# A change to a kernel

A Trainium2 kernel in raw Bass. Each change is traced through the code before it is run; then its result is given, and at the end why.

## The inputs

From the reference program:

~~~python
D_MODEL = 1024
BATCH = 1
SEQ = 256
DEPTH = 1
HEAD_DIM = 64
N_HEADS_FOX = 8
N_HEADS_MOBA = 8
FOX_WIDTH = N_HEADS_FOX * HEAD_DIM
MOBA_WIDTH = N_HEADS_MOBA * HEAD_DIM
MIX_WIDTH = FOX_WIDTH + MOBA_WIDTH
IN_WIDTH = 3 * FOX_WIDTH + 3 * MOBA_WIDTH + N_HEADS_FOX
Q_BLOCK = 128
MOBA_BLOCK = 256
MOBA_TOPK = 3
MOBA_Q_CHUNK = 64
NUM_BUCKETS = 32
MAX_DISTANCE = 128
N_EXPERTS = 32
TOP_K = 4
D_EXPERT = D_MODEL
SWIGLU_LIMIT = 7.0
SWIGLU_ALPHA = 1.702
EXPERT_ROW_BLOCK = 128
RMS_EPS = 1e-6
DEPTH_2 = 2
GRID_W = 64
A_HEADS = 8
A_KV_HEADS = 2
A_GROUPS = A_HEADS // A_KV_HEADS
ROPE_THETA = 10000.0
POOL_WINDOWS = (2, 4, 8, 16)
POOL_GROUP = 128
POOL_WIDTH = POOL_GROUP * len(POOL_WINDOWS)
C_HEADS = 8
NA_ROWS = 8
NA_COLS = 16
A_Q = A_HEADS * HEAD_DIM
A_KV = A_KV_HEADS * HEAD_DIM
C_W = C_HEADS * HEAD_DIM
N_BRANCH = 3
BRANCH_WIDTH = 512
IN_WIDTHS = (A_Q, A_KV, A_KV, POOL_WIDTH, C_W, C_W, C_W, N_BRANCH * D_MODEL)
D_IN = sum(IN_WIDTHS)
D_FF = 2816
CONV_W = 3
def setup_inputs(seed=0):
    out = dict(first_inputs(seed))
    for name, value in second_inputs(seed + 1).items():
        if name != "x":
            out[name + "_2"] = value
    return out
def setup_inputs(seed=0):
    import zlib
    import numpy as np
    out = dict(_drawn_inputs(seed))
    spreads = {}
    factors = {'g_post_ffn': 2.857,
     'b_gate_up': 8.0,
     'b_down': 8.0,
     'qk_norm_q_2': 5.612,
     'qk_norm_k_2': 5.384,
     'conv_b_2': 5.023}
    for name, (base, spread) in spreads.items():
        noise = np.random.default_rng([zlib.crc32(name.encode()), seed]).standard_normal(out[name].shape)
        drawn = base * np.exp(spread * noise) if base else spread * noise
        out[name] = jnp.asarray(drawn.astype(out[name].dtype))
    for name, factor in factors.items():
        out[name] = (out[name] * factor).astype(out[name].dtype)
    return out
~~~

## The kernel

This version passes the check below. Parts that the changes do not touch are left out, as marked.

~~~python
import math
import concourse.bass as bass
import numpy as np
from concourse import mybir
from contextlib import ExitStack
F32 = mybir.dt.float32
F32R = mybir.dt.float32r
I32 = mybir.dt.int32
U32 = mybir.dt.uint32
ALU = mybir.AluOpType
ACT = mybir.ActivationFunctionType
AX_X = mybir.AxisListType.X
P = 128
T = 256
TT = T // P
# ... lines 16 to 18 left out
HEADS, DH = 8, 64
# ... lines 20 to 38 left out
LAYERS = 2
A_KV = 2
GRID_W, GRID_H = 64, T // 64
NA_ROWS, NA_COLS = 8, 16
RPB_ROW = 2 * NA_COLS - 1
RPB_HEAD = (2 * NA_ROWS - 1) * RPB_ROW
# ... lines 45 to 57 left out
def shape_tables():
# ... lines 59 to 65 left out
    col = np.arange(P) % GRID_W
    first = np.clip(col - NA_COLS // 2, 0, GRID_W - NA_COLS)
    key = np.arange(GRID_W)[None, :]
    inside = (key >= first[:, None]) & (key < first[:, None] + NA_COLS)
# ... lines 70 to 81 left out
    for st in range(TT):
        tok = st * P + np.arange(P)
        for pos in (tok // GRID_W, tok % GRID_W):
# ... lines 85 to 117 left out
def halves_slots():
# ... lines 119 to 123 left out
    for l in range(LAYERS):
# ... lines 125 to 159 left out
    def attention(self, s, after_scores, after=None):
        for tt in range(TT):
# ... lines 162 to 185 left out
def plan_first():
# ... lines 187 to 204 left out
    for l in range(LAYERS):
# ... lines 206 to 293 left out
        self.engine, self.semaphore, self.base, self.n = engine, semaphore, 0, 0
# ... lines 295 to 299 left out
        self.before, self.per_turn = (self.base + self.n if i is not None else 0), per_turn
# ... lines 301 to 304 left out
def build(nc, x_in, c_in, w_ada, b_ada, g_pre_mix, g_post_mix, w_in, b_forget, rel_bias, w_out, g_pre_ffn,
          g_post_ffn, w_router, b_router, w_gate_up, b_gate_up, w_down, b_down, norm_mix_pre, norm_mix_post,
          norm_ffn_pre, norm_ffn_post, w_in2, b_gate2, qk_q, qk_k, w_pool, pool_scale, rpb, w_branch, w_out2,
# ... lines 308 to 311 left out
    with ExitStack() as ctx:
        def sb(name, width, dt=F32, parts=P):
            return ctx.enter_context(nc.sbuf_tensor(name, [parts, width], dt))
        def sem(name):
            return ctx.enter_context(nc.semaphore(name))
# ... lines 317 to 404 left out
        slot_tables = little(2 * (BLOCKS + 1))
        slot_token, slot_gate = slot_tables[:, 0:BLOCKS + 1], slot_tables[:, BLOCKS + 1:]
        assert used[0] <= 2040, used
        at = [0]
        def moe(n, memory=qkv):
            a = at[0]
            at[0] += n
            return memory[:, a:a + n]
        xgT = moe(512).rearrange("p (b j s) -> p b j s", b=4, j=2)
        actT = moe(512).rearrange("p (b j s) -> p b j s", b=4, j=2)
        xrow, glu, lin, sig = (moe(512) for _ in range(4))
        bdown, staged_qkv = moe(D)[0:EXPERTS, :], moe(UNIT)
        assert at[0] <= 6144
        brows, act_row = glu, lin
        at[0] = 1280
        posT, gateT = (moe(T, mixT_t)[0:EXPERTS, :] for _ in range(2))
        onehot, sel = moe(BLOCKS + 1, mixT_t)[0:EXPERTS, :], by_tile(moe(TT * CAP, mixT_t))
        assert at[0] <= 2048
        at[0] = 4 * 512
        equal4, equalg = (moe(TT * TOPK * EXPERTS).rearrange("p (t k e) -> p t k e", t=TT, k=TOPK) for _ in range(2))
        begin_diag = moe(EXPERTS)[0:EXPERTS, :]
        at_slot = by_tile(moe(TT * EXPERTS))
        at4 = by_tile(moe(TT * TOPK))
        n_ranks = TT * TOPK
        slot4, block4 = (moe(n_ranks) for _ in range(2))
        done_e, begun_e = (moe(BLOCKS + 1)[0:EXPERTS, :] for _ in range(2))
        assert at[0] <= 6 * 512
        logits4 = moe(T)
        assert at[0] <= 6 * 512
        in_slot = qkv[:, 6 * 512:8 * 512].rearrange("p (r s) -> p r s", r=n_ranks)
        in_block = mixT_t[:, 0:n_ranks * 2 * (BLOCKS + 1)].rearrange("p (r b) -> p r b", r=n_ranks)
        staged_at = [probs_t[:, 0:UNIT], probs_t[:, UNIT:2 * UNIT], hT_t[:, :], const("bands"), staged_qkv, side[:, :]]
        assert len(staged_at) == STAGED and all(a.shape[1] == UNIT for a in staged_at)
        after_picks = table_at["picks"][0]
        assert table_at["causal"] == (after_picks + 512, 512)
        bias_halves = [consts_r[:, after_picks + 512 * i:after_picks + 512 * i + 512] for i in range(2)]
        y_halves = out_r[:, 0:2 * 512].rearrange("p (a n) -> p a n", a=2)
        selT = out_r[:, 1024:1024 + T]
        numbers, token, fold = const("numbers"), const("token"), const("fold")
        slots = numbers[:, 0:CAP]
        blocks, experts = numbers[:, 0:BLOCKS + 1], numbers[:, 0:EXPERTS]
        qk = qkv[:, 0:1280].rearrange("p (t n) -> p t n", t=TT)
        qTa, kTa, va2 = q4(1280), qkv[:, 2304:2816].rearrange("p (g t) -> p g t", g=A_KV), v2(2816, P)
        pu = vc = v2(3072)
        qTc, kTc = q4(4096), q4(5120)
        params = mixT_t[:, 0:LAYERS * 256].rearrange("p (l i n) -> p l i n", l=LAYERS, i=2)
        bias_l = scratch(2048, 4096).rearrange("p (t h k) -> p t h k", t=TT, h=HEADS)
        turned_l = scratch(6144, 4096).rearrange("p (h c q) -> p h c q", h=HEADS, c=TT)
        gqk = scratch(6400, 2 * DH).rearrange("p (i d) -> p i d", i=2)
        wpool = scratch(7040, 512).rearrange("p (g d) -> p g d", g=4)
        diffT = scratch(7552, 1024).rearrange("p (c t) -> p c t", c=4)
        qksq = scratch(8576, 1280).rearrange("p (t n) -> p t n", t=TT)
        rope1 = probs_t[:, 0:1280].rearrange("p (t n) -> p t n", t=TT)
        rope2 = probs_t[:, 1280:2560].rearrange("p (t n) -> p t n", t=TT)
        kdup = probs_t[:, 2560:3072].rearrange("p (t g c d) -> p t g c d", t=TT, g=A_KV, c=2)
        gpost2 = [side[:, 0:1024], side[:, 1024:2048]]
        gates = [qkv[:, 4096:6144], qkv[:, 0:2048], htok_t[:, :]]
        gates = [g.rearrange("p (c t) -> p c t", c=KC) for g in gates]
        merged = gates[0]
        gated_hi, low_1, low_2 = (a[:, :].rearrange("p (c t) -> p c t", t=T) for a in (gated_hi_t, gated_lo_t, gated_lo_rest_t))
        def gated_lo(c, n=None):
            part, at_ = (low_1, c) if c < FT - 12 else (low_2, c - (FT - 12))
            return part[:, at_, :] if n is None else part[:, at_:at_ + n, :]
        conv = [probs_t[:, 512 * i:512 * i + 512].rearrange("p (m t) -> p m t", m=2) for i in range(4)]
        up_rows = [htok_t[:, 512 * j:512 * j + 512].rearrange("p (t n) -> p t n", t=TT) for j in range(3)]
        hT_both = hT_both_t[:, :].rearrange("p (h k t) -> p h k t", h=2, k=KC)
        hT_lo, hT_hi = hT_both[:, 0, :, :], hT_both[:, 1, :, :]
        halves_of = [[split_t[:, (2 * i + j) * UNIT:(2 * i + j + 1) * UNIT] for j in range(2)] for i in range(HALVES)]
        halves_of.append([qkv_r[:, 2048 + j * UNIT:2048 + (j + 1) * UNIT] for j in range(2)])
        halves_of += [[ring_r[:, (a + j) * UNIT:(a + j + 1) * UNIT] for j in range(2)] for a in (7, 9)]
        mixT_hi = ring_r[:, 7 * UNIT:7 * UNIT + 12 * T].rearrange("p (c t) -> p c t", c=12)
        mixT_lo = gated_lo_rest_t[:, :].rearrange("p (c t) -> p c t", c=12)
        half_slot, half_owner = halves_slots()
        squared = [[probs_t[:, 1024 * (2 * tt + i):1024 * (2 * tt + i) + 1024] for i in range(2)] for tt in range(TT)]
        columns, next_columns = sb("columns", COLUMNS), sb("next_columns", COLUMNS)
        qkms, qkr = sb("qkms", TT * (HEADS + A_KV))[:, :], sb("qkr", TT * (HEADS + A_KV))[:, :]
        def columns_of(l):
            return (columns, next_columns)[l]
        def tap(l, first_column, f):
            return columns_of(l)[:, first_column + f:first_column + f + 1]
# ... lines 485 to 491 stand in the diff
        fox_in, vectors_in = sem("fox_in"), sem("vectors_in")
        cleared, cond_rows = sem("cleared"), sem("cond_rows")
        high_first, low_first, out_high, hT_whole = (sem(n) for n in ("high_first", "low_first", "out_high", "hT_whole"))
        landed = [sem(f"landed{s}") for s in range(RING + 4)]
        first_order, first_slot, first_turn, first_held = first_slots()
        landed_moe = [sem(f"landed_moe{s}") for s in range(MOE_UNITS)]
        landed_staged = [sem(f"landed_staged{s}") for s in range(STAGED)]
        bands_in, pick_ready = sem("bands_in"), sem("pick_ready")
        landed_l = [sem(f"landed_l{s}") for s in range(RING_L)]
        high_done, low_done, hT_high = (sem(n) for n in ("high_done", "low_done", "hT_high"))
        unit_done, tile_done = sem("unit_done"), sem("tile_done")
        unit_done_l, tile_done_l = sem("unit_done_l"), sem("tile_done_l")
        bank_free = [sem(f"bank_free{b}") for b in range(8)]
        bank_free_l = [sem(f"bank_free_l{b}") for b in range(8)]
        dve_own, act_own, pool_own = sem("dve_own"), sem("act_own"), sem("pool_own")
        negmax_ready, exp_done, prob_ready = (sem(n) for n in ("negmax_ready", "exp_done", "prob_ready"))
        squares, means, roots = sem("squares"), sem("means"), sem("roots")
        h_ready, fox_ready, scan_in, log_in = sem("h_ready"), sem("fox_ready"), sem("scan_in"), sem("log_in")
        table_out, rpb_out, table_in, x_mid = sem("table_out"), sem("rpb_out"), sem("table_in"), sem("x_mid")
        gates_in, gates_exp, route_ready = sem("gates_in"), sem("gates_exp"), sem("route_ready")
        bias_in = sem("bias_in")
        moe_used = [sem(f"moe_used{s}") for s in range(MOE_UNITS)]
        sel_ready, gathered, xrow_ready, xg_turned, xg_ready = (sem(n) for n in ("sel_ready", "gathered", "xrow_ready", "xg_turned", "xg_ready"))
        begins_ready, in_slot_ready, slots_filled, slots_ready, sums_clear = (
            sem(n) for n in ("begins_ready", "in_slot_ready", "slots_filled", "slots_ready", "sums_clear"))
        bias_high, bias_ready, y_high = sem("bias_high"), sem("bias_ready"), sem("y_high")
        clamped, sig_ready, act_ready, act_turned, actT_ready = (sem(n) for n in ("clamped", "sig_ready", "act_ready", "act_turned", "actT_ready"))
        y_ready, moe_done, tile_rows = sem("y_ready"), sem("moe_done"), sem("tile_rows")
        layer_in, params_in, gpost_in = sem("layer_in"), sem("params_in"), sem("gpost_in")
        bias_l_in, bias_masked = sem("bias_l_in"), sem("bias_masked")
        mixed_high, mixed_low, summed, low_copied, gated = (
            sem(n) for n in ("mixed_high", "mixed_low", "summed", "low_copied", "gated"))
# ... lines 524 to 530 stand in the diff
            def __init__(self):
                self.n = {}
            def __call__(self, s):
                self.n[id(s)] = self.n.get(id(s), 0) + 1
                return self.n[id(s)]
        def full(name):
            job = JF[name]
            return (unit_done if name in UNIT_TILES else tile_done), job[2]
        def full_l(name, l):
            job = JL[name]
            if name in UNIT_TILES_L:
                return unit_done_l, l * N_UNITS + job[2]
            return tile_done_l, l * N_TILES + job[2]
        def emptied(name):
            return bank_free[JF[name][0]], JF[name][1] + 1
        def emptied_l(name, l):
            b, use, _ = JL[name]
            return bank_free_l[b], l * layer.uses[b] + (use + 2)
        UNIT_TILES = {f"ada{r}" for r in range(3)} | set(IN1) | {f"mix{j}" for j in range(4)}
        UNIT_TILES_L = set(IN2) | {f"branch{u}{i}" for u in range(6) for i in range(2)}
        UNIT_TILES_L |= {f"{n}{j}" for n in ("mix", "down") for j in range(4)}
        UNIT_TILES_L |= set(UP_ROWS) | {n + part for n in IN2[11:] + UP_NAMES[3:] for part in "ab"}
        def up_part(bank, j, m):
            return bank(UP_NAMES[j])[:, m * T:m * T + T] if j < 3 else bank(UP_NAMES[j] + "ab"[m])[:, T:2 * T]
        def unit_at(slot):
            return ring[:, slot * UNIT:(slot + 1) * UNIT]
        def landed_unit(u, l):
            return landed_l[u % RING_L], l * (16 * N_UNITS // RING_L) + 16 * (u // RING_L + 1)
        def low_half_done(u, l):
            return low_done, l * len(SPLIT) + (SPLIT.index(u) + 1)
        def split_halves(u, l):
            return halves_of[half_slot[l, u]]
        def first_landed(u):
            return landed[first_slot[u]], 16 * first_turn[u]
        def first_unit(u):
            s = first_slot[u]
            return unit_at(s) if s < RING else (const("bands"), qkv[:, 0:UNIT], side[:, :], htok_t[:, :])[s - RING]
        def first_halves(u):
            n = SPLIT_1.index(u)
            high = MOE_UNITS - HALVES + n % HALVES if n < len(IN1) else MOE_UNITS - OUT_UNITS + n - len(IN1)
            return [ring_r[:, slot * UNIT:(slot + 1) * UNIT] for slot in (high, first_slot[u])]
        def rows_unit(slot):
            return unit_at(slot).rearrange("p (k n) -> p k n", k=2)
        @block.sync
        def _(sp):
            w_in_v = w_in[0].rearrange("(k p) n -> p k n", p=P)
            w_out_v = w_out[0].rearrange("(k p) n -> p k n", p=P)
            sources = [w_ada[0, P * k:P * k + P, 0:UNIT] for k in range(KC)]
            sources += [w_in_v[:, :, 256 * u:256 * u + 256] for u in range(len(IN1))]
            sources += [w_ada[0, P * k:P * k + P, UNIT:2 * UNIT] for k in range(KC)]
            ada2 = [w_ada[0, P * k:P * k + P, 2 * UNIT:3 * UNIT] for k in range(KC)]
            out_sources = [w_out_v[:, 2 * u:2 * u + 2, :] for u in range(OUT_UNITS)]
            sources += ada2[:KC // 2] + out_sources[:2] + ada2[KC // 2:] + out_sources[2:]
            for u in first_order:
                source = sources[u]
                if u == 4:
                    sp.dma_start(x, x_in[0].rearrange("(t p) d -> p t d", p=P)).then_inc(x_in_sem, 16)
                if first_held[u] is not None:
                    sp.wait_ge(unit_done, first_held[u] + 1)
                elif u == 26:
                    sp.wait_ge(unit_done, KC + len(IN1))
                elif u == 27:
                    sp.wait_ge(*full("ascore17"))
                elif u == 29:
                    sp.wait_ge(*full("h3"))
                shape = first_unit(u) if len(source.shape) == 2 else first_unit(u).rearrange(
                    "p (k n) -> p k n", k=source.shape[1])
                sp.dma_start(shape, source).then_inc(landed[first_slot[u]], 16)
            def hidden_rows(e):
                return w_gate_up[0, bass.ds(e, 1)].rearrange("e (k p) n -> (e p) k n", p=P)
            def load_staged(e, u):
                sp.dma_start(staged_at[u], hidden_rows(e)[:, u, :]).then_inc(landed_staged[u], 16)
            def load_unit(e, u):
                if u < KC:
                    sp.dma_start(unit_at(u), hidden_rows(e)[:, u, :]).then_inc(landed_moe[u], 16)
                else:
                    wdn = w_down[0, bass.ds(e, 1)].rearrange("e (v p c) n -> (e p) v (c n)", p=P, c=2)
                    sp.dma_start(unit_at(u), wdn[:, u - KC, :]).then_inc(landed_moe[u], 16)
            def blocks_before(e):
                return sp.value_load(lists[0:1, bass.ds(BLOCKS + e, 1)], min_val=1, max_val=BLOCKS)
# ... lines 611 to 655 left out
            for l in range(LAYERS):
# ... lines 657 to 668 left out
                for u, source in enumerate(order):
# ... lines 670 to 678 left out
                    sp.dma_start(unit_at(u % RING_L).rearrange("p (k n) -> p k n", k=source.shape[1]), source)\
                        .then_inc(landed_l[u % RING_L], 16)
            for tt in range(TT):
                sp.wait_ge(layer_in, TT * LAYERS + tt + 1)
                sp.dma_start(out[0, P * tt:P * tt + P, :], x[:, tt, :]).then_inc(out_done, 16)
            sp.wait_ge(out_done, 16 * TT)
        @block.tensor
        def _(pe):
# ... lines 687 to 894 left out
            pe.wait_ge(columns_in, 16 * LAYERS * COLUMNS_IN)
            for l in range(LAYERS):
# ... lines 897 to 1085 left out
            with pe.Fori(1, n_blocks) as i:
                e = pe.value_load(lists[0:1, bass.ds(i, 1)], min_val=0, max_val=EXPERTS - 1)
                rows_block(i, e, False)
            pe.wait_ge(bdown_in, 16)
# ... lines 1090 to 1092 left out
            for l in range(LAYERS):
# ... lines 1094 to 1166 left out
        def _(dve):
# ... lines 1168 to 1246 left out
            def shift(to):
                return lambda row, half: dve.tensor_copy(to[:, half], row)
            def gain(to, g):
                return lambda row, half: dve.scalar_tensor_tensor(out=to[:, half], in0=row, scalar=1.0,
                                                                  in1=g[:, half], op0=ALU.add, op1=ALU.mult)
            def gate(to, g):
                return lambda row, half: dve.tensor_tensor(to[:, half], row, g[:, half], ALU.mult)
# ... lines 1254 to 1294 left out
            for l, to in enumerate((columns, next_columns)):
                await_full(f"columns{l}")
                leave(dve.tensor_copy(to[:, :], bank(f"columns{l}")[:, 0:COLUMNS]), f"columns{l}")
# ... lines 1298 to 1450 left out
            with dve.Fori(0, n_blocks) as i:
                own.loop(i, 2)
                dve.wait_ge(gathered, i + 1)
                select(bass.ds(i + 1, 1))
# ... lines 1455 to 1464 left out
                dve.tensor_scalar(selT, numbers, 1.0, slot_token[:, bass.ds(i, 1)], ALU.add, ALU.is_equal)
                dve.wait_ge(y_high, i + 1)
                for half in range(2):
                    here, there = (slice(CAP * a, CAP * a + CAP) for a in (half, 1 - half))
                    last = dve.scalar_tensor_tensor(out=y_halves[there, half, :], in0=banks[6][here, :],
                                                    scalar=slot_gate[here, bass.ds(i, 1)],
# ... lines 1471 to 1527 left out
            for l in range(LAYERS):
# ... lines 1529 to 1601 left out
                dve.wait_ge(bias_masked, l + 1)
                keep_scores("c", lambda tt, h: bias_l[:, tt, h, :])
# ... lines 1604 to 1669 left out
        def _(act):
# ... lines 1671 to 1679 left out
            def copy(name, to, scale=1.0, width=512):
                await_full(name)
                source = bank(name)[0:to.shape[0], 0:width]
                if len(to.shape) == 3:
                    source = source.rearrange("p (a b) -> p a b", a=to.shape[1])
                leave(act.activation(to, source, ACT.Copy, scale=scale), name)
# ... lines 1686 to 1710 left out
            def squares_of(tt, sources):
                to = htok[:, tt, :] if state["l"] is None else squared[tt][0]
                for half in range(2):
                    act.activation(to[:, 512 * half:512 * half + 512], sources[half], ACT.Square, scale=D ** -0.5,
# ... lines 1715 to 1724 left out
            def pre_root(tt, signal):
                act.wait_ge(signal, seen(signal))
                to = qkv[:, 2048 + 1024 * tt:3072 + 1024 * tt] if state["l"] is None else squared[tt][1]
                own(act.activation(to, x[:, tt, :], ACT.Square, scale=D ** -0.5, accum_out=meansq[:, tt:tt + 1]))
                tile_root(tt)
            act.dma_start(crow, c_in[0].rearrange("(k p) -> k p", p=P)).then_inc(cond_in, 16)
# ... lines 1731 to 1733 left out
            act.dma_start(gpre_m, g_pre_mix[0].partition_broadcast(P)).then_inc(gpre_in, 16)
            act.wait_ge(cond_in, 16)
# ... lines 1736 to 1752 left out
            def projections(names, views):
                for n in names:
                    i = int(n[-1])
                    to = views[n[:-1]]
                    if n[0] == "v":
                        copy(n, to[:, :, 256 * i:256 * i + 256])
                    else:
                        copy(n, to[:, 2 * i:2 * i + 2, :], scale=QK_SCALE if n[0] == "q" else 1.0)
# ... lines 1761 to 1826 left out
            def rows_high(i):
                act.wait_ge(down_done, i + 1)
                for half in range(2):
                    here = slice(CAP * half, CAP * half + CAP)
                    last = act.activation(y_halves[here, half, :], banks[6][here, :], ACT.Copy,
                                          scale=slot_gate[here, bass.ds(i, 1)])
# ... lines 1833 to 1857 left out
            def copy_low(name, to):
                await_full(name + "a")
                for m, part in enumerate("ab"):
                    last = act.activation(to(m), bank(name + part)[:, 0:T], ACT.Copy)
                last.then_inc(low_copied, 1)
            for l in range(LAYERS):
# ... lines 1864 to 1962 left out
                post_root(1)
                take_high(l, FIRST_UP + 2)
                pre_root(1, x_mid)
                turn_high("g", 1, c_ffn)
                for j, n in enumerate(UP_ROWS):
                    copy(n, up_rows[j])
                    take_high(l, FIRST_UP + 3 + j)
                def gelu(c):
                    for n in [f"gate{c}"] if c == 0 else [f"gate{c}{part}" for part in "ab"]:
                        act.wait_ge(*emptied_l(n, l))
                    cv = conv[2 * (c % 2) + 1]
                    act.activation(cv, cv, ACT.Gelu_apprx_tanh).then_inc(gelu_ready, 1)
                for c in range(UPAIRS):
                    if c >= 2:
                        act.wait_ge(conv_ready, l * (UPAIRS - 1) + (c - 1))
                    for half, name in enumerate(("val", "gate")):
                        n = f"{name}{c}"
                        j = 2 * c + half
                        if j < 3:
                            await_full(n)
                        else:
                            copy_low(n, lambda m: conv[j % 4][:, m, :])
                            take_high(l, FIRST_UP + j + 3)
                            act.wait_ge(summed, seen(summed))
                        for m in range(2):
                            f = FT * half + 2 * c + m
                            last = act.activation(conv[j % 4][:, m, :], up_part(bank, j, m), ACT.Identity, scale=tap(l, 44, f),
                                                  bias=c_bias[:, f:f + 1])
                        last.then_inc(conv_in, 1)
                        if c and half == 0:
                            gelu(c - 1)
                gelu(UPAIRS - 1)
                act.activation(spare, eps, ACT.Sqrt)
                take_high(l, *range(FIRST_DOWN + 3, N_UNITS))
            for tt in range(TT):
                layer_squares("down", tt)
                post_root(tt)
        @block.gpsimd
        def _(pool):
            own = Chain(pool, pool_own)
            def along(a, layer_):
                return a[layer_].rearrange("(f p) -> f p", p=P)
            for layer_ in range(LAYERS):
                conv_rows = conv_w[layer_].rearrange("c (f p) -> (c f) p", p=P)
                loads = [((0, 88), 0, conv_rows[0:88, :]), ((88, 112), 0, along(b_gate2, layer_)),
                         ((112, 120), 0, along(norm_mix_pre, layer_)), ((120, 128), 0, along(norm_ffn_pre, layer_)),
                         ((0, 44), 1, conv_rows[88:132, :]), ((44, 88), 1, along(conv_b, layer_)),
                         ((88, 92), 1, along(pool_scale, layer_))]
                assert len(loads) == COLUMNS_IN
                for rows, i, source in loads:
                    pool.dma_start(params[slice(*rows), layer_, i, :], source).then_inc(columns_in, 16)
            pool.wait_ge(cleared, 1)
            pool.wait_ge(unit_done, KC - 2)
            early = sum(table_at[n][1] for n in ("ident", "ones", "picks"))
            w_f = w_in[0].rearrange("(k p) n -> p k n", p=P)[:, :, 6 * MIX:6 * MIX + HEADS]
            masks, rest = slice(early, bands_from), slice(bands_from + bands_n, shape_table.shape[1])
            loads = [(consts[:, masks], shape_table[:, masks]), (consts[:, rest], shape_table[:, rest]),
                     (wf, w_f), (rel33[0:BUCKETS, :], rel_bias),
                     *[(bforget[group, :], b_forget[0].rearrange("(h a) -> h a", a=1)) for group in fox_groups]]
            assert 16 * len(loads) == SMALL_IN
            for to, source in loads:
                pool.dma_start(to, source).then_inc(small_in, 16)
            for j in range(4):
                pool.wait_ge(*emptied(f"h{j}"))
            pool.tensor_tensor(hT, hT1_hi.bitcast(F32), hT1_lo.bitcast(F32), ALU.add).then_inc(hT_whole, 1)
            pool.dma_start(side[0:FOX_ROWS, :], fox_table).then_inc(fox_in, 16)
            pool.wait_ge(*emptied("table"))
            pool.dma_start(distance_rows, trow).then_inc(table_out, 16)
            pool.wait_ge(table_out, 16)
            pool.dma_start(distances.rearrange("q h d -> q (h d)"),
                           distance_rows.rearrange("h d -> (h d)").partition_broadcast(P)).then_inc(table_out, 16)
            pool.wait_ge(table_out, 32)
            for tt in range(TT):
                pitch = HEADS * 2 * T
                keys = keys_of(tt, None)
                shifted = bass.AP(distances.tensor, T - 1 - P * tt, [[pitch - 1, P], [2 * T, HEADS], [1, keys]])
                pool.dma_start(tables[:, tt, :, 0:keys], shifted).then_inc(table_in, 16)
            loads = [(gpost_m, g_post_mix[0].partition_broadcast(P)), (gpre_f, g_pre_ffn[0].partition_broadcast(P)),
                     (gpost_f, g_post_ffn[0].partition_broadcast(P)),
                     (wrt, w_router[0].rearrange("(k p) e -> p k e", p=P)), (brt, b_router[0].partition_broadcast(P))]
# ... lines 2043 to 2061 stand in the diff
            pool.tensor_copy(bias_halves[0], brows).then_inc(bias_high, 1)
            pool.wait_ge(bias_high, 1)
            pool.tensor_tensor(bias_halves[1], brows, bias_halves[0].bitcast(F32), ALU.subtract).then_inc(bias_ready, 1)
            def pick_rows(rows):
                pool.tensor_copy(pick_r[:, 0:4 * CAP].rearrange("p (r s) -> p r s", r=4),
                                 ident[:, rows].unsqueeze(2).broadcast_to([P, 4, CAP])).then_inc(pick_ready, 1)
            pool.wait_ge(*full("logits"))
            pool.wait_ge(bias_ready, 1)
            pick_rows(slice(0, 4))
            pool.wait_ge(*emptied("list"))
            with pool.Fori(1, EXPERTS) as e:
                blocks_before = pool.value_load(lists[0:1, bass.ds(BLOCKS + e, 1)], min_val=1, max_val=BLOCKS)
                landings = pool.snap(16 * e)
                pool.wait_ge(moe_used[0], blocks_before)
                pool.tensor_tensor(passed[:, STAGED:], zeros[:, 0:1], zeros[:, 0:1], ALU.add)
                pick_rows(bass.ds(4 * e, 4))
                for u in range(STAGED):
                    pool.wait_ge(landed_moe[u], 16)
                    pool.wait_ge(landed_staged[u], landings)
                    pool.wait_ge(moe_used[u], blocks_before)
                    pool.tensor_tensor(passed[:, u:u + 1], zeros[:, 0:1], zeros[:, 0:1], ALU.add)
                    pool.tensor_copy(unit_at(u), staged_at[u]).then_inc(landed_moe[u], 1)
                pool.wait_ge(landed_moe[STAGED - 1], e + 16)
# ... lines 2085 to 2091 stand in the diff
                         (gqk[:, 1, :], qk_k[l].partition_broadcast(P)),
                         (wpool, w_pool[l].rearrange("g c d -> c g d"))]
                assert len(loads) == PARAMS_IN
                for to, source in loads:
                    pool.dma_start(to, source).then_inc(params_in, 16)
                pool.wait_ge(unit_done_l, l * N_UNITS + EARLY)
# ... lines 2098 to 2109 stand in the diff
                            [P, GRID_H, GRID_W]), ALU.add)
                last.then_inc(bias_masked, 1)
                for c in range(UPAIRS):
                    pool.wait_ge(gelu_ready, l * UPAIRS + (c + 1))
                    value, gate = conv[2 * (c % 2)], conv[2 * (c % 2) + 1]
                    high = gated_hi[:, 2 * c:2 * c + 2, :]
                    own(pool.tensor_tensor(high, value, gate, ALU.mult))
                    own(pool.tensor_tensor(value, value, gate, ALU.mult))
                    pool.tensor_tensor(gated_lo(2 * c, 2), value, high.bitcast(F32), ALU.subtract)\
                        .then_inc(conv_ready if c < UPAIRS - 1 else gated_ready, 1)
_INS = ["x", "c", "w_ada", "b_ada", "g_pre_mix", "g_post_mix", "w_in", "b_forget", "rel_bias", "w_out", "g_pre_ffn",
        "g_post_ffn", "w_router", "b_router", "w_gate_up", "b_gate_up", "w_down", "b_down", "norm_mix_pre_2",
        "norm_mix_post_2", "norm_ffn_pre_2", "norm_ffn_post_2", "w_in_2", "b_gate_2", "qk_norm_q_2", "qk_norm_k_2",
        "w_pool_2", "pool_scale_2", "rpb_2", "w_branch_2", "w_out_2", "w_up_2", "conv_w_2", "conv_b_2", "w_down_2"]
def kernel(**inputs):
    import concourse.bacc as bacc
    from concourse.bass_utils import run_bass_kernel_spmd
    nc = bacc.Bacc("TRN2", target_bir_lowering=False, num_devices=1)
    table, table_at, fox = shape_tables()
    arrays, args = {}, []
    for name in _INS:
        arrays[f"in_{name}"] = np.ascontiguousarray(inputs[name])
    arrays["shape_table"], arrays["fox_table"] = table, fox
    for name, a in arrays.items():
        args.append(nc.dram_tensor(name, a.shape, mybir.dt.from_np(a.dtype), kind="ExternalInput").ap())
    args.append(nc.dram_tensor("out_x", (1, T, D), F32, kind="ExternalOutput").ap())
    build(nc, *args, table_at)
    return run_bass_kernel_spmd(nc, [arrays], core_ids=[0]).results[0]["out_x"]
~~~

## The check

Each version is built for the chip and then run in the instruction-level simulator with its race detector on. The run must end, and the outputs must be finite and agree with the reference within bounds. A version can fail by a data race, a semaphore race, a deadlock, NaN or inf, wrong values, a read of memory that it has not written, or a refusal by the build. The simulator fills memory that was never written with NaN and refuses most reads of bytes that still belong to an earlier tile.

## Change 1, to the kernel above

~~~diff
--- before.py
+++ after.py
@@ -485,7 +485,6 @@
         distance_rows = nc.dram_tensor("distance_rows", (HEADS, 2 * T), F32, kind="Internal").ap()
         distances = nc.dram_tensor("distances", (P, HEADS, 2 * T), F32, kind="Internal").ap()
         rpb_copies = nc.dram_tensor("rpb_copies", (LAYERS, GRID_W, HEADS * RPB_HEAD), F32, kind="Internal").ap()
-        neighbours = nc.dram_tensor("neighbours", (LAYERS, P, TT, HEADS, T), F32, kind="Internal").ap()
         banks = [ctx.enter_context(nc.psum_tensor(f"bank{b}", [P, 512], F32)) for b in range(8)]
         consts_in, bada_in, gpre_in, small_in, x_in_sem = sem("consts_in"), sem("bada_in"), sem("gpre_in"), sem("small_in"), sem("x_in")
         columns_in, forget_in = sem("columns_in"), sem("forget_in")
@@ -524,7 +523,7 @@
         merged_sum, merged_high, hT_chunk = sem("merged_sum"), sem("merged_high"), sem("hT_chunk")
         qk_means, rope_ready, branch_ready, gated_ready = sem("qk_means"), sem("rope_ready"), sem("branch_ready"), sem("gated_ready")
         conv_in, conv_ready, gelu_ready = sem("conv_in"), sem("conv_ready"), sem("gelu_ready")
-        out_done, cond_in, bdown_in, neighbours_out = (sem(n) for n in ("out_done", "cond_in", "bdown_in", "neighbours_out"))
+        out_done, cond_in, bdown_in = (sem(n) for n in ("out_done", "cond_in", "bdown_in"))
         hidden_done, down_done = moe_used[KC - 1], moe_used[MOE_UNITS - 1]
         block = ctx.enter_context(nc.Block())
         class Seen:
@@ -2043,19 +2042,6 @@
             assert 16 * len(loads) == VECTORS_IN
             for to, source in loads:
                 pool.dma_start(to, source).then_inc(vectors_in, 16)
-            for layer_ in range(LAYERS):
-                pool.dma_start(rpb_copies[layer_], rpb[layer_].rearrange("h r c -> (h r c)").partition_broadcast(GRID_W))\
-                    .then_inc(rpb_out, 16)
-            pool.wait_ge(rpb_out, 16 * LAYERS)
-            pitch = HEADS * RPB_HEAD
-            for layer_ in range(LAYERS):
-                for r in range(GRID_H):
-                    for rk in range(GRID_H):
-                        start = layer_ * GRID_W * pitch + (rk - r + NA_ROWS - 1) * RPB_ROW + NA_COLS - 1
-                        source = bass.AP(rpb_copies.tensor, start, [[pitch - 1, GRID_W], [RPB_HEAD, HEADS], [1, GRID_W]])
-                        to = neighbours[layer_, GRID_W * (r % 2):GRID_W * (r % 2) + GRID_W, r // 2, :,
-                                        GRID_W * rk:GRID_W * rk + GRID_W]
-                        pool.dma_start(to, source).then_inc(neighbours_out, 16)
             pool.wait_ge(h_ready, 3)
             pool.dma_start(brows, b_gate_up[0].rearrange("e (r n) -> (e r) n", r=4)).then_inc(bias_in, 16)
             pool.wait_ge(bias_in, 16)
@@ -2085,7 +2071,10 @@
             pool.wait_ge(landed_moe[STAGED - 1], 16 + EXPERTS - 1)
             pool.dma_start(bdown, b_down[0]).then_inc(bdown_in, 16)
             pool.dma_start(const("bands"), shape_table[:, bands_from:bands_from + bands_n]).then_inc(bands_in, 16)
-            pool.wait_ge(neighbours_out, 16 * LAYERS * GRID_H * GRID_H)
+            for layer_ in range(LAYERS):
+                pool.dma_start(rpb_copies[layer_], rpb[layer_].rearrange("h r c -> (h r c)").partition_broadcast(GRID_W))\
+                    .then_inc(rpb_out, 16)
+            pool.wait_ge(rpb_out, 16 * LAYERS)
             for l in range(LAYERS):
                 pool.wait_ge(layer_in, TT * l + TT)
                 loads = [(gqk[:, 0, :], qk_q[l].partition_broadcast(P)),
@@ -2098,12 +2087,18 @@
                 posts = [(gpost2[0], norm_mix_post[l].partition_broadcast(P)),
                          (gpost2[1], norm_ffn_post[l].partition_broadcast(P))]
                 assert len(posts) == GPOST_IN
-                pool.dma_start(bias_l.rearrange("p t h k -> p (t h k)"),
-                               neighbours[l].rearrange("p t h k -> p (t h k)")).then_inc(bias_l_in, 16)
+                pitch = HEADS * RPB_HEAD
+                for tt in range(TT):
+                    for r in (2 * tt, 2 * tt + 1):
+                        for rk in range(GRID_H):
+                            start = l * GRID_W * pitch + (rk - r + NA_ROWS - 1) * RPB_ROW + NA_COLS - 1
+                            source = bass.AP(rpb_copies.tensor, start, [[pitch - 1, GRID_W], [RPB_HEAD, HEADS], [1, GRID_W]])
+                            to = bias_l[GRID_W * (r % 2):GRID_W * (r % 2) + GRID_W, tt, :, GRID_W * rk:GRID_W * rk + GRID_W]
+                            pool.dma_start(to, source).then_inc(bias_l_in, 16)
                 for to, source in posts:
                     pool.dma_start(to, source).then_inc(gpost_in, 16)
-                pool.wait_ge(bias_l_in, 16 * (l + 1))
                 for tt in range(TT):
+                    pool.wait_ge(bias_l_in, 16 * GRID_H * (GRID_H * l + 2 * tt + 2))
                     for h in range(HEADS):
                         piece = bias_l[:, tt, h, :].rearrange("p (r c) -> p r c", c=GRID_W)
                         last = pool.tensor_tensor(piece, piece, const("window").unsqueeze(1).broadcast_to(
~~~

### Trace

1. The hunks in order.
 - Lines 485-491: drops the DRAM tensor `neighbours`, (2, 128, 2, 8, 256).
 - Line 524: drops the semaphore `neighbours_out`.
 - Line 2043, early on the Pool queue: drops two DMAs into `rpb_copies`, the `rpb_out` wait at 32, and 2 × 4 × 4 = 32 DMAs from `rpb_copies` into `neighbours`.
 - Line 2085, after the expert loop: drops the `neighbours_out` wait at 512. The two `rpb_copies` DMAs and the `rpb_out` wait move here.
 - Line 2098, per layer: replaces one DMA `neighbours[l]` to `bias_l` by 16 DMAs straight from `rpb_copies`, each adding 16 to `bias_l_in`. The wait 16·(l+1) before the tile loop becomes a wait inside it, 16·GRID_H·(GRID_H·l + 2·tt + 2).

2. Does any printed line still use a removed name? `neighbours` and `neighbours_out` appeared at their definitions and in the Pool lines now deleted. The new tuple unpack has three targets, `out_done, cond_in, bdown_in`, and three names. `pitch` is needed at the new place, and `pitch = HEADS * RPB_HEAD` stands there before use. Nothing printed dangles.

3. Is `rpb_copies` written before it is read? Both layers' copies are issued with `.then_inc(rpb_out, 16)`, followed by `pool.wait_ge(rpb_out, 16 * LAYERS)`, which is 32. Two DMAs give exactly 32, so the wait needs all of both. The gathers follow on the same engine after that wait. The moved read is closed by that full count.

4. Are the source addresses in bounds? RPB_ROW = 31, RPB_HEAD = 15·31 = 465, pitch = 8·465 = 3720. For l = 0, r = 3, rk = 0, start = (0−3+7)·31+15 = 139. Partition q begins at q·3720 + 139 − q; at q = 63 that is 76 within its own copy, not negative. At the other end, r = 0, rk = 3: start = 10·31+15 = 325, and h = 7, k = 63, q = 0 reaches 325 + 3255 + 63 = 3643, below 3720. For l = 1 the base adds 64·3720, the second layer's copy. All elements read were written, and each partition stays in its own copy.

5. Does the destination cover the tile, with the right rows? `bias_l` is `scratch(2048, 4096)` seen as p, t=2, h=8, k=256. For tt = 0, r is 0 and 1, giving partitions 0:64 and 64:128. For tt = 1, r is 2 and 3, again 0:64 and 64:128. Each rk writes 64 columns at 64·rk, so four fill 256. This is the old mapping `r // 2`, `r % 2`. Shapes match: [64, 8, 64] on both sides, the last dim contiguous in both, the partition in dim 0. Values land where the old path put them.

6. Is the overwrite of `bias_l` still ordered after its earlier users? The gathers stand after `pool.wait_ge(unit_done_l, l * N_UNITS + EARLY)`, the place of the old single load, subject to lines between that are left out. The same bytes are written from the same queue, with no earlier start for the first of them. No new exposure is visible from that side.

7. Do the wait totals add up? Layer 0 adds 16·16 = 256. At l = 0, tt = 0 the wait is 64·2 = 128, which is eight DMAs; at tt = 1 it is 64·4 = 256, all sixteen. At l = 1, tt = 0 it is 64·6 = 384 = 256 + 128; at tt = 1 it is 512 = 32 DMAs. The totals are reachable, so no wait hangs.

8. But which increments meet the tt = 0 wait? The loop `for tt in range(TT)` issues all sixteen DMAs first, with no wait between, all on `bias_l_in`. When Pool reaches the wait for 128, the eight DMAs of tt = 1 are in flight as well and can supply up to 128 more. Each SDMA engine posts its own +1. The Trainium skill's DMA page says that two DMAs in flight sharing one semaphore can let a wait for the first pass on the second's early engine completions, and recommends one semaphore per in-flight slot.

9. Could queue order on Pool close that? All sixteen come from one SWDGE queue. An engine's strongly ordered increment covers only that engine's earlier writes, and nothing orders DMAs across the 16 engines. A fast engine may post its increments for tt = 1 while a slow one has not finished its share of tt = 0. For example, fifteen engines at 8 increments each plus 8 from their tt = 1 shares reach 128 with the sixteenth at 0. So 128 is not proof of the first eight landing.

10. What follows the wait? `last = pool.tensor_tensor(piece, piece, const("window")...)` reads and rewrites `bias_l[:, 0, h, :]`, exactly the bytes of the first eight DMAs. If one lands late it overwrites the masked sum, or the read sees old scratch contents. The tt = 1 wait comes after these reads and so does not protect them.

11. Layer 1 at 384 has the same shape: 256 from layer 0 is settled by the tt = 1 wait, then sixteen more are in flight with a wait for eight. The old code had one DMA per layer on `bias_l_in`, so its wait could be met only by the right increments.

12. Is anything else met earlier? `const("bands")` is loaded as before. The removed `neighbours_out` wait guarded only the deleted tensor. The DMAs to `gpost2` use their own `gpost_in`. The new operands are plain DMAs and unchanged Pool adds on SBUF.

13. Weighing: addresses, values, totals and the moved `rpb_copies` load close. The partial-count wait on `bias_l_in` does not; different sets of increments can satisfy it, on every run, at layer 0, tt = 0. The forecast is a semaphore race there. The remaining doubt is whether the checker treats DMAs of one Pool queue as completing in order, which would let it pass; an unordered access on `bias_l` would be the data-race side of the same fault.

Verdict before the run: it fails with a semaphore race (chance of passing: 30 in 100).

### Result

The version failed with a semaphore race.

~~~text
SemaphoreRace: Pool (I-11380) waits for semaphore $228 bias_l_in >= 128, which can be met by Pool (I-11361) (incremented it to 16), Pool (I-11362) (incremented it to 32), Pool (I-11363) (incremented it to 48), Pool (I-11364) (incremented it to 64), Pool (I-11365) (incremented it to 80), Pool (I-11366) (incremented it to 96), Pool (I-11367) (incremented it to 112), Pool (I-11368) (incremented it to 128) and also by Pool (I-11369) (incremented it to 144), Pool (I-11370) (incremented it to 160), Pool (I-11371) (incremented it to 176), Pool (I-11372) (incremented it to 192), Pool (I-11373) (incremented it to 208), Pool (I-11374) (incremented it to 224), Pool (I-11375) (incremented it to 240), Pool (I-11376) (incremented it to 256): on hardware the wait may pass after either.
~~~

## Trying a fix

Step 8 found this: the wait at 128 on `bias_l_in` counts I-11361 to I-11368 (tile 0), but I-11369 to I-11376 (tile 1) can also meet it. The repair tried is a separate semaphore per tile; that keeps the direct gathers and the per-tile waits.

~~~diff
--- before.py
+++ after.py
@@ -518,5 +518,5 @@
         y_ready, moe_done, tile_rows = sem("y_ready"), sem("moe_done"), sem("tile_rows")
         layer_in, params_in, gpost_in = sem("layer_in"), sem("params_in"), sem("gpost_in")
-        bias_l_in, bias_masked = sem("bias_l_in"), sem("bias_masked")
+        bias_l_in, bias_masked = [sem(f"bias_l_in{tt}") for tt in range(TT)], sem("bias_masked")
         mixed_high, mixed_low, summed, low_copied, gated = (
             sem(n) for n in ("mixed_high", "mixed_low", "summed", "low_copied", "gated"))
@@ -2095,9 +2095,9 @@
                             source = bass.AP(rpb_copies.tensor, start, [[pitch - 1, GRID_W], [RPB_HEAD, HEADS], [1, GRID_W]])
                             to = bias_l[GRID_W * (r % 2):GRID_W * (r % 2) + GRID_W, tt, :, GRID_W * rk:GRID_W * rk + GRID_W]
-                            pool.dma_start(to, source).then_inc(bias_l_in, 16)
+                            pool.dma_start(to, source).then_inc(bias_l_in[tt], 16)
                 for to, source in posts:
                     pool.dma_start(to, source).then_inc(gpost_in, 16)
                 for tt in range(TT):
-                    pool.wait_ge(bias_l_in, 16 * GRID_H * (GRID_H * l + 2 * tt + 2))
+                    pool.wait_ge(bias_l_in[tt], 16 * 2 * GRID_H * (l + 1))
                     for h in range(HEADS):
                         piece = bias_l[:, tt, h, :].rearrange("p (r c) -> p r c", c=GRID_W)
~~~

Each tile's semaphore gets eight DMAs per layer, so 128 and then 256 are full counts, and layer 1's gathers are issued after layer 0's waits. The added semaphore replaces the removed `neighbours_out`, so the total matches the passing version. The remaining risks are a left-out line that names `bias_l_in`, which is unlikely because the change altered its counts only in Pool, and an ordering fault on `bias_l` that the first message hid. Chance of passing: 88 in 100.

The patched version passed the check.

The run bears out one semaphore per tile: the message is gone and no fault hid behind it. The patch cures the fault, since at each wait on `bias_l_in[tt]` every increment issued on it so far is needed. It gives up neither the direct gathers nor the per-tile waits, and costs one more semaphore than the failing version. The forecast's "unlikely" was a guess at left-out lines. The patched version was not run on a chip.

## Why change 1 failed

The rule is the message's, and the Trainium skill's DMA page states it too: a wait proves a DMA landed only if no increment of a later DMA in flight can stand in for one of its own. Before the change a layer had one DMA on `bias_l_in` and a wait for its full count.

A chip would be exposed: the mask add may read a `piece` before its gather lands, or a late gather may overwrite the sum. The page reports stale reads of this kind on trn2.

The trace in hindsight. The forecast was right. Step 8 decided it, and step 9 supplied the engine arithmetic: 15·8 + 8 = 128 with one engine at 0. The totals 128, 256, 384 and 512 in step 7 recount correctly.

Step 6 is false where it says "subject to lines between that are left out": the printed wait on `unit_done_l` is followed directly by the hunk that opens with `posts`, so no line between is missing. Its conclusion, that the change adds no exposure to earlier users, holds: the gathers write the same tile from the same place as the old load.

The result settles step 13's doubt whether DMAs of one Pool queue count as completing in order: the checker does not take them so. Layer 1's wait at 384 (step 11) has the same fault by the code, but the message does not name it.

To carry over. When one DMA is split into several on one semaphore and the wait is split too, check that every increment a wait does not count is ordered after the wait, or after the increments that it counts; a partial count over DMAs in flight together does not prove that the first ones have landed, even on one queue.
